# A change to a kernel

A Trainium2 kernel in Tile. Each change is traced through the code before it is run; then its result is given, and at the end why.

## The inputs

From the reference program:

~~~python
D_MODEL = 1024
BATCH = 1
SEQ = 256
DEPTH = 2
N_MIXERS = 2
POOL_WINDOWS = (2, 4, 8, 16)
N_POOL_GROUPS = len(POOL_WINDOWS)
POOL_GROUP_DIM = D_MODEL // N_POOL_GROUPS
HEAD_DIM = 64
N_HEADS = D_MODEL // HEAD_DIM
DIL_CONFIGS = ((128, 1), (512, 4), (2048, 16))
N_DIL_GROUPS = len(DIL_CONFIGS)
ATTN_WIDTH = N_HEADS * HEAD_DIM
QKV_WIDTH = N_DIL_GROUPS * 3 * ATTN_WIDTH
D_FF = 2816
MACARON_WEIGHT = 0.5
ALPHA = (2.0 * DEPTH) ** 0.25
BETA = (8.0 * DEPTH) ** -0.25
LN_EPS = 1e-5
MASK_VALUE = -1e30
kernel_name = "hybrid_pool_dilated_attn_macaron_deepnorm"
_drawn_inputs = setup_inputs
def setup_inputs(seed: int = 0) -> dict:
    key = jax.random.key(seed)
    ks = jax.random.split(key, 16)
    n_pool = (DEPTH + 1) // 2
    n_attn = DEPTH // 2
    f32 = jnp.float32
    def nrm(k, shape, scale):
        return jax.random.normal(k, shape, f32) * scale
    return {
        "x": jax.random.normal(ks[0], (BATCH, SEQ, D_MODEL), f32),
        "ffn1_w_gate": nrm(ks[1], (DEPTH, D_MODEL, D_FF), D_MODEL ** -0.5),
        "ffn1_w_up": nrm(ks[2], (DEPTH, D_MODEL, D_FF), D_MODEL ** -0.5),
        "ffn1_w_down": nrm(ks[3], (DEPTH, D_FF, D_MODEL), BETA * D_FF ** -0.5),
        "ffn2_w_gate": nrm(ks[4], (DEPTH, D_MODEL, D_FF), D_MODEL ** -0.5),
        "ffn2_w_up": nrm(ks[5], (DEPTH, D_MODEL, D_FF), D_MODEL ** -0.5),
        "ffn2_w_down": nrm(ks[6], (DEPTH, D_FF, D_MODEL), BETA * D_FF ** -0.5),
        "ln_gain": 1.0 + nrm(ks[7], (DEPTH, 3, D_MODEL), 0.02),
        "ln_bias": nrm(ks[8], (DEPTH, 3, D_MODEL), 0.02),
        "pool_w_in": nrm(ks[9], (n_pool, D_MODEL, D_MODEL), D_MODEL ** -0.5),
        "pool_w_group": nrm(ks[10], (n_pool, N_POOL_GROUPS, POOL_GROUP_DIM, POOL_GROUP_DIM),
                            POOL_GROUP_DIM ** -0.5),
        "pool_scale": 1.0 + nrm(ks[11], (n_pool, D_MODEL), 0.1),
        "pool_w_out": nrm(ks[12], (n_pool, D_MODEL, D_MODEL), BETA * D_MODEL ** -0.5),
        "attn_w_qkv": nrm(ks[13], (n_attn, D_MODEL, QKV_WIDTH), D_MODEL ** -0.5),
        "attn_w_out": nrm(ks[14], (n_attn, ATTN_WIDTH, D_MODEL), BETA * ATTN_WIDTH ** -0.5),
    }
def setup_inputs(seed=0):
    import zlib
    import numpy as np
    out = dict(_drawn_inputs(seed))
    spreads = {}
    factors = {}
    for name, (base, spread) in spreads.items():
        noise = np.random.default_rng([zlib.crc32(name.encode()), seed]).standard_normal(out[name].shape)
        drawn = base * np.exp(spread * noise) if base else spread * noise
        out[name] = jnp.asarray(drawn.astype(out[name].dtype))
    for name, factor in factors.items():
        out[name] = (out[name] * factor).astype(out[name].dtype)
    return out
~~~

## The kernel

This version passes the check below. Parts that the changes do not touch are left out, as marked.

~~~python
import math
from contextlib import ExitStack, contextmanager
import numpy as np
import concourse.bass as bass
import concourse.tile as tile
from concourse import mybir
from concourse._compat import with_exitstack
F32 = mybir.dt.float32
F32R = mybir.dt.float32r
AF = mybir.ActivationFunctionType
ALU = mybir.AluOpType
AX = mybir.AxisListType
PSUM = bass.MemoryType.PSUM
P = 128
D = 1024
S = 256
DEPTH = 2
KT = D // P
D_FF = 2816
NFF = D_FF // P
# ... lines 21 to 26 left out
LN_EPS = 1e-5
QSCALE = HEAD_DIM ** -0.5
FAR = 1e31
HALVES = (slice(0, 64), slice(64, 128))
# ... lines 31 to 55 stand in the diff
        self.kind, self.tile, self.free = kind, tile_, 0.0
# ... lines 57 to 90 stand in the diff
        j.at += 1
        self.free[engine] = start + us
        j.ready = start + us + 0.08
        if j.done:
            self.jobs.remove(j)
# ... lines 96 to 117 stand in the diff
    def _load(self, r):
        u, half = self.units[self.loads // 2], self.loads % 2
        n = u.n // 2
        start = max(r.free, self.free["sp"])
        self.nc.sync.dma_start(out=r.tile[:, :n], in_=u.src[:, half * n:(half + 1) * n])
        self.free["sp"] = start + 0.1
        self.dma = max(self.dma, start) + self.DMA_US * n / 1024
        self.landed[self.loads] = self.dma + self.LANDING_US
        self.raw_of[self.loads] = r
        r.free = None
        self.loads += 1
    def _cast(self, u, half, slot, start):
        if half == 0:
            u.slot, slot.free = slot, None
        n = u.n // 2
        raw = self.raw_of[self.casts].tile
        self.nc.scalar.copy(out=slot.tile[:, 0, half * n:(half + 1) * n], in_=raw[:, :n])
        self.free["act"] = start + self.us("act", n)
        self.cast_end[self.casts] = self.free["act"] + 0.08
        self.casts += 1
    def _sub(self, u, half, start):
        n = u.n // 2
        s = slice(half * n, (half + 1) * n)
        r = self.raw_of.pop(self.subs)
        self.nc.vector.tensor_tensor(out=u.slot.tile[:, 1, s], in0=r.tile[:, :n],
                                     in1=u.slot.tile[:, 0, s].bitcast(F32), op=ALU.subtract)
        self.free["dve"] = start + self.us("dve", n)
        r.free = u.end[half] = self.free["dve"] + 0.08
        self.subs += 1
    @staticmethod
    def us(engine, n):
        return 0.18 + n * 0.00085 if engine == "act" else 0.16 + n * 0.00104
    def act(self, n, fn):
        return ("act", self.us("act", n), fn)
# ... lines 152 to 174 stand in the diff
        return both[:, 0, :u.n], both[:, 1, :u.n]
    def release(self, u):
        u.slot.free = self.pe + self.LAG
    def product(self, us, fn):
# ... lines 179 to 184 stand in the diff
            for t in kept:
                self.until(lambda t=t: t.free is not None)
                pool.remove(t)
# ... lines 188 to 194 stand in the diff
    wpool = ctx.enter_context(tc.tile_pool(name="wpool", bufs=1))
    xpool = ctx.enter_context(tc.tile_pool(name="xpool", bufs=1))
# ... lines 197 to 203 stand in the diff
            self.tile = psum.tile([P, 512], F32, name=name)
            self.readers = []
    rings = dict(acc=[Bank(f"acc{n}") for n in range(4)], mm=[Bank(f"mm{n}") for n in range(2)],
                 tr=[Bank(f"tr{n}") for n in range(2)])
    def bank(tag):
        ring = rings[tag]
        b = ring.pop(0)
        ring.append(b)
        need(*b.readers)
        b.readers = []
        return b
# ... lines 215 to 218 left out
    def raws(pool, name, n, last=None):
        made = [Slot("raw", pool.tile([P, 1024], F32, name=f"{name}{k}")) for k in range(n)]
        for r in made:
            r.last = None if last is None else 2 * q.units.index(last) + 1
# ... lines 223 to 229 left out
    gb = lnpool.tile([P, 2, D], F32, name="gb")
    ys = [lnpool.tile([P, D], F32, name=f"y{n}") for n in range(2)]
    xs = xpool.tile([P, KT, 2 * S], F32R, name="xT")
    xh, xl = xs[:, :, :S], xs[:, :, S:]
    def split(hi, lo, src, n, scale=None):
        if scale is None:
            return [act(n, lambda: nc.scalar.copy(out=hi, in_=src)),
                    dve(n, lambda: nc.vector.tensor_tensor(out=lo, in0=src, in1=hi.bitcast(F32), op=ALU.subtract))]
# ... lines 238 to 246 stand in the diff
            nc.tensor.matmul(o, lhsT=ll, rhs=rh, start=False, stop=last)
        product(us, trace)
    def mm_wide(o, w, k, first, last):
        wh, wl = w
        def trace():
            nc.tensor.matmul(o, lhsT=wh, rhs=xs[:, k], start=first, stop=False)
            nc.tensor.matmul(o[:, S:], lhsT=wl, rhs=xh[:, k], start=False, stop=last)
# ... lines 254 to 257 left out
    def ln_params(i):
        nc.sync.dma_start(out=gb, in_=ln_p[i:i + 1].broadcast_to([P, 2, D]))
    def transpose_x(y, done, tt, b):
        ts = slice(tt * P, (tt + 1) * P)
        bs = slice(b * 4, (b + 1) * 4)
        k_ = bank("tr")
        need(done)
        tr = k_.tile.rearrange("p (k t) -> p k t", k=4)
        for k in range(4):
            c = b * 4 + k
            product(0.109, lambda: nc.tensor.transpose(tr[:, k, :], y[:, c * P:(c + 1) * P], ident))
        k_.readers.append(job(*split(xh[:, bs, ts], xl[:, bs, ts], tr, 512)))
        return k_.readers[-1]
    class LayerNorm:
        def __init__(self, y, weight, n_least):
            self.y, self.weight, self.least = y, weight, n_least
            self.stats = small.tile([P, 4, 6], F32, tag="stats", name="stats", bufs=2)
            self.pieces, self.jobs, self.at = [], [], 0
        def piece(self, b, n):
            y, weight, least, stats, a = self.y, self.weight, self.least, self.stats, b.tile[:, :n]
            s = slice(self.at, self.at + n)
            self.pieces.append(s)
            self.at = s.stop
            b.readers.append(job(dve(n, lambda: nc.vector.scalar_tensor_tensor(
                out=y[:, s], in0=y[:, s], scalar=ALPHA / weight, in1=a, op0=ALU.mult, op1=ALU.add))))
            self.jobs.append(job(*[dve(least, lambda c=c: nc.vector.bn_stats(out=stats[:, c // least, :],
                                                                              in_=y[:, c:c + least]))
                                   for c in range(s.start, s.stop, least)], after=[b.readers[-1]]))
        def end(self):
# ... lines 287 to 290 left out
            first = job(dve(50, lambda: nc.vector.bn_aggr(out=mv, in_=stats[:, :D // least])),
                        dve(1, lambda: nc.vector.tensor_scalar_add(ve, mv[:, 1:2], LN_EPS / weight ** 2)),
                        after=self.jobs)
            power = job(("pool", 0.97, lambda: nc.gpsimd.tensor_tensor(out=rstd, in0=ve, in1=neg_half, op=ALU.pow)),
                        after=[first])
            centred = []
            for s in self.pieces:
                centred.append(job(dve(s.stop - s.start + 60, lambda s=s: nc.vector.scalar_tensor_tensor(
                    out=y[:, s], in0=y[:, s], scalar=mv[:, 0:1], in1=gb[:, 0, s],
                    op0=ALU.subtract, op1=ALU.mult)), after=[first]))
            done = []
            for s in self.pieces:
                done.append(job(dve(s.stop - s.start + 60, lambda s=s: nc.vector.scalar_tensor_tensor(
                    out=y[:, s], in0=y[:, s], scalar=rstd, in1=gb[:, 1, s],
                    op0=ALU.mult, op1=ALU.add)), after=[power, *centred]))
            return done
    def finish(steps, weight, at):
        done = []
        x0 = []
        for tt in range(2):
            ln = LayerNorm(ys[tt], weight, 512)
            for n, b in enumerate(steps(tt)):
                if b is not None:
                    ln.piece(b, 512)
                if tt:
                    for half in range(2):
                        if n == at[half]:
                            x0.append(transpose_x(ys[0], done[0][half], 0, half))
            done.append(ln.end())
        return x0, [lambda b=b: transpose_x(ys[1], done[1][b], 1, b) for b in range(2)]
    def finish_last(steps, weight):
        for tt in range(2):
            ln = LayerNorm(ys[tt], weight, 512 if tt == 0 else 256)
            for b in steps(tt):
                if b is not None:
                    ln.piece(*b)
            for s, done in zip(ln.pieces, ln.end()):
                need(done)
                nc.sync.dma_start(out=out[tt * P:(tt + 1) * P, s], in_=ys[tt][:, s])
# ... lines 330 to 336 stand in the diff
        ahead = len(listed)
        listed += dn[:ahead // 2]
        for f in range(ahead, NFF):
            listed.append(gu[f])
# ... lines 341 to 343 left out
    def ffn(i, n_ln, x0, second, gu, dn, hpool):
        first, last = i == 0, i == 3
        n_major = 0 if first else N_TOKEN_MAJOR
        hT, ready = {}, {}
        n_places = N_HELD + 1
# ... lines 349 to 352 left out
        if n_major:
# ... lines 354 to 357 left out
            hmT = []
            for f in range(n_major):
                hT[f] = (hmh[:, f], hml[:, f])
            def major(tt, f):
                ts = slice(tt * P, (tt + 1) * P)
                b = bank("mm")
                ps = b.tile
# ... lines 365 to 371 stand in the diff
                    act(P, lambda: nc.scalar.activation(out=o, in_=ps[:, :P], func=AF.Silu)),
                    dve(P, lambda: nc.vector.tensor_tensor(out=o, in0=o, in1=ps[:, P:2 * P], op=ALU.mult))))
                hm_done[tt].append(b.readers[-1])
                if tt:
                    q.release(gu[f])
            def major_T(tt):
                b = bank("tr")
                tr = b.tile[:, :n_major * P]
                need(*hm_done[tt])
                for f in range(n_major):
                    fs = slice(f * P, (f + 1) * P)
                    product(0.109, lambda: nc.tensor.transpose(tr[:, fs], hm[tt][:, fs], ident))
                ts = slice(tt * P, (tt + 1) * P)
                b.readers.append(job(*split(hmh[:, :, ts], hml[:, :, ts],
                                            tr.rearrange("p (f t) -> p f t", f=n_major), n_major * P)))
                hmT.append(b.readers[-1])
            need(*x0)
# ... lines 389 to 392 left out
            need(*x1)
# ... lines 394 to 397 left out
        acc = [[bank("acc") for _ in range(2)] for _ in range(2)]
        cuts = [[512, 512], [512, 512]]
        if last:
            acc[1].append(rings["tr"][0])
            cuts[1] = [512, 256, 256]
        def down(f, tt, j):
            if j == len(acc[tt]) - 1 and tt == 1 and last and f == 0:
                need(*acc[tt][j].readers)
                acc[tt][j].readers = []
            need(ready.get(f))
            hh, hl = hT[f]
            wh, wl = q.need_unit(dn[f // 2])
# ... lines 410 to 416 stand in the diff
        done = 0
        for f in range(n_major, NFF):
            if first and f == 0:
                wh, wl = load_first()
            else:
                q.need_unit(gu[f], 1)
                wh, wl = gu[f].slot.tile[:, 0], gu[f].slot.tile[:, 1]
            whv = wh.rearrange("p (k m n) -> p k m n", k=KT, m=2)
            wlv = wl.rearrange("p (k m n) -> p k m n", k=KT, m=2)
# ... lines 426 to 432 stand in the diff
                        mm_wide(b[m].tile, (whv[:, k, m], wlv[:, k, m]), k, k == 0, k == KT - 1)
                for m in range(2):
                    b[m].readers.append(job(*join((h, up)[m], b[m].tile)))
                    jobs.append(b[m].readers[-1])
            else:
                for m in range(2):
                    b = bank("mm")
                    for k in range(KT):
                        if m == 0 and k == KT // 2:
                            q.need_unit(gu[f])
                        mm_wide(b.tile, (whv[:, k, m], wlv[:, k, m]), k, k == 0, k == KT - 1)
                        if n_major and f == n_major and (m, k) == (1, KT // 2 - 1):
                            major_T(1)
                            ready.update({g: hmT[1] for g in range(n_major)})
                    b.readers.append(job(*join((h, up)[m], b.tile), after=[ready.get(f - 2 + m)]))
                    jobs.append(b.readers[-1])
                    if m == 0:
                        jobs[0] = job(act(S, lambda h=h: nc.scalar.activation(out=h, in_=h, func=AF.Silu)),
                                      after=[jobs[0]])
                q.release(gu[f])
            if first and f == 0:
                q.release(first_unit)
                jobs[0] = job(act(S, lambda h=h: nc.scalar.activation(out=h, in_=h, func=AF.Silu)), after=[jobs[0]])
            hT[f] = places[f % n_places]
            ready[f] = job(dve(S, lambda h=h: nc.vector.tensor_tensor(out=h, in0=h, in1=up, op=ALU.mult)),
                           *split(*hT[f], h, S), after=jobs)
            if f == 6:
                ln_params(n_ln)
                if first:
                    load_x()
            while n_major <= f and done < min(f, NFF - N_HELD):
                for tt in range(2):
                    for j in range(len(acc[tt])):
                        down(done, tt, j)
                done += 1
        def steps(tt):
            for j in range(len(acc[tt])):
                for f in range(NFF - N_HELD, NFF):
                    down(f, tt, j)
                    if f < NFF - 1:
                        yield None
                yield (acc[tt][j], cuts[tt][j]) if last else acc[tt][j]
        if last:
            return finish_last(steps, 0.5)
        return finish(steps, 0.5, (N_HELD, N_HELD + 1))
    def project_out(units, lhs, lhs_done, i, early, left=(), leave=None):
        ln_params(i)
        left = list(left)
        accs = [[bank("mm") for _ in range(2)], None]
        count = 0
        def one(tt, j, k):
            nonlocal count
            ts = slice(tt * P, (tt + 1) * P)
            wh, wl = q.need_unit(units[k // 2])
# ... lines 487 to 493 stand in the diff
            while left and left[0][0] <= count:
                left.pop(0)[1]()
            return accs[tt][j] if k == KT - 1 else None
        def steps(tt):
            if tt == 0:
                for k in range(early):
                    for j in range(2):
                        yield one(0, j, k)
                if left:
                    accs[1] = [bank("acc") for _ in range(2)]
                    for k in range(N_MEANWHILE):
# ... lines 505 to 515 stand in the diff
                for j in range(2):
                    for k in range(ahead if j == 0 else 0, KT):
                        yield one(1, j, k)
        return finish(steps, 1.0, AT_PROJ)
    def pool_mixer(x0, second, w, win_unit, group_unit, pp, yp):
        yT = [(yp.tile([P, S], F32R, name=f"yTh{e}"), yp.tile([P, S], F32R, name=f"yTl{e}")) for e in range(KT)]
        uh = pp.tile([P, 2, D], F32R, name="uh")
        ul = pp.tile([P, 2, D], F32R, name="ul")
        scale = pp.tile([P, KT], F32, name="scale")
        nc.sync.dma_start(out=scale, in_=pool_scale)
        u_done = {}
        need(*x0)
        x1 = []
        for tt in range(2):
# ... lines 530 to 545 stand in the diff
        m_tiles = [(pp.tile([P, 2 * S], F32R, name=f"mh{n}"), pp.tile([P, 2 * S], F32R, name=f"ml{n}"))
                   for n in range(2)]
        y_done = [None] * KT
        win = q.need_unit(win_unit)
        gw = [t.rearrange("p (g c e) -> p g c e", g=4, c=2) for t in q.need_unit(group_unit)]
        def pooled(g):
            b = bank("mm")
            for c in range(2):
                cs = slice((2 * g + c) * P, (2 * g + c + 1) * P)
# ... lines 555 to 561 stand in the diff
            return mh, ml, b.readers[-1]
        def grouped(g, m):
            b = bank("tr")
            ps = b.tile
            need(m[2])
            for e in range(2):
# ... lines 568 to 574 stand in the diff
                k = 2 * g + e
                ops.append(split(yT[k][0], yT[k][1], ps[:, e * S:(e + 1) * S], S, scale=scale[:, k:k + 1]))
            done = job(ops[0][0], ops[1][0], ops[0][1], ops[1][1])
            b.readers.append(done)
            y_done[2 * g] = y_done[2 * g + 1] = done
        before = None
        for g in range(4):
            now = pooled(g)
            if before is not None:
# ... lines 584 to 589 left out
    def attention(x0, second, v_units, qk_units, ap, op):
# ... lines 591 to 611 left out
        left = []
        step = 0
        def stepped():
            nonlocal step
            step += 1
            while left and left[0][0] <= step:
                left.pop(0)[1]()
        def values(p, tt):
            v12 = v12s[p % 2]
            ts = slice(tt * P, (tt + 1) * P)
            b = bank("mm")
            ps = b.tile
# ... lines 624 to 630 stand in the diff
            v = ap.tile([P, 2, 2, 64], F32R, tag="v0", name="v0", bufs=4)
            ops = split(v[:, :, 0, :], v[:, :, 1, :], ps[:, :P].rearrange("p (h e) -> p h e", h=2), P)
            v0s[p, tt] = v
            for c in range(2):
                for g in range(2):
                    ops.append(act(P, lambda c=c, g=g: nc.scalar.copy(
                        out=v12[HALVES[g], tt, c],
                        in_=ps[HALVES[c], P + g * P:P + (g + 1) * P].rearrange("p (h e) -> p h e", h=2))))
            b.readers.append(job(*ops))
            v_done[p, tt] = b.readers[-1]
        def scores(p, tt, qs, ks_, qk_done):
            ts = slice(tt * P, (tt + 1) * P)
            bs = [bank("acc") for _ in range(2)]
            need(*qk_done)
            sc = [b.tile for b in bs]
            sb = sc[1].rearrange("p (h g k) -> p h g k", h=2, g=2)
            k0 = ks_[0][0]
            for h in range(2):
                o = sc[0][:, h * 256:(h + 1) * 256]
                product(0.12, lambda: nc.tensor.matmul(o, lhsT=qs[0][0][:, h, ts], rhs=k0[:, h],
                                                       start=True, stop=False))
# ... lines 652 to 658 stand in the diff
                s = ap.tile([P, 384], F32, tag="s", name="s", bufs=4)
                near = small.tile([P, 1], F32, tag="nm", name="nm", bufs=8)
                nm = small.tile([P, 1], F32, tag="nm", name="nm", bufs=8)
                total = small.tile([P, 1], F32, tag="total", name="total")
# ... lines 663 to 667 left out
                def dilated(c, r, h=h, s=s, near=near, nm=nm):
                    nc.vector.tensor_tensor_reduce(
                        out=s[r, 256:].rearrange("p (g k) -> p g k", g=2),
                        in0=dist[r, tt, 256:].rearrange("p (g k) -> p g k", g=2),
                        in1=sb[r, h, :, c * 64:(c + 1) * 64],
                        scale=_alibi(2 * p + h), scalar=near[r], op0=ALU.add, op1=ALU.min, accum_out=nm[r])
                seen = job(dve(350, nearest), *[dve(220, lambda c=c, r=r, f=dilated: f(c, r))
                                                for c, r in enumerate(HALVES)])
                for b in bs:
                    b.readers.append(seen)
                soft.append((s, job(
# ... lines 679 to 681 left out
                    dve(250, lambda s=s, inv=inv: nc.vector.tensor_scalar_mul(s, s, inv)), after=[seen])))
            return soft
        def transposed(s, s_done, tt, h, ph, ph_done):
            ts = slice(tt * P, (tt + 1) * P)
            b = bank("tr")
            need(s_done)
            tr = b.tile[:, :384].rearrange("p (n q) -> p n q", n=3)
            for n in range(3):
                product(0.109, lambda: nc.tensor.transpose(tr[:, n, :], s[:, n * P:(n + 1) * P], ident))
            b.readers.append(job(*split(ph[h][0][:, :, ts], ph[h][1][:, :, ts], tr[:, 0:2, :], 256),
                                 act(P, lambda: nc.scalar.copy(out=ph[h][2][:, tt], in_=tr[:, 2, :]))))
            ph_done.append(b.readers[-1])
        def weighted(p, ph, ph_done):
# ... lines 695 to 697 left out
            b = bank("tr")
            need(v_done[p, 0], v_done[p, 1], *ph_done)
            o = b.tile.rearrange("p (h q) -> p h q", h=2)
            for h in range(2):
                def first_group(kt, part, **flags):
                    product(0.12, lambda: nc.tensor.matmul(
                        o[:, h, :], lhsT=v0[kt][:, h].rearrange("p a e -> p (a e)"),
                        rhs=ph[h][part][:, kt, :], **flags))
# ... lines 706 to 708 left out
                for tt in range(2):
                    for c, r in enumerate(HALVES):
# ... lines 711 to 720 left out
        def leave(p, qs, ks_, qk_done):
            ph = [(ap.tile([P, 2, S], F32R, tag="ph", name="ph", bufs=3),
                   ap.tile([P, 2, S], F32R, tag="pl", name="pl", bufs=3),
                   ap.tile([P, 2, P], F32, tag="p12", name="p12", bufs=3)) for _ in range(2)]
            soft, ph_done = {}, []
            def score(tt):
                soft[tt] = scores(p, tt, qs, ks_, qk_done)
            first = [lambda tt=tt: score(tt) for tt in range(2)]
            then = [lambda tt=tt, h=h: transposed(*soft[tt][h], tt, h, ph, ph_done)
                    for tt in range(2) for h in range(2)]
            begin = step + (LATER if p == 0 else 0)
            left.extend((begin + at, do) for at, do in zip(AT_LEFT, first + then + [lambda: weighted(p, ph, ph_done)]))
# ... lines 733 to 740 left out
        for p in range(N_PAIRS):
# ... lines 742 to 744 left out
            qs, ks_, qk_done = [], [], []
            for g in range(N_GROUPS):
                u = qk_units[p][g]
                wh, wl = q.need_unit(u)
                whv = wh.rearrange("p (k m n) -> p k m n", k=KT, m=2)
                wlv = wl.rearrange("p (k m n) -> p k m n", k=KT, m=2)
                ps, joined = [], []
                for m, tag in enumerate(("mm", "acc")):
# ... lines 753 to 756 left out
                    ps.append(ap.tile([P, S], F32, tag="qk", name="qk", bufs=4))
                    joined.append(job(*join(ps[m], b.tile)))
                    b.readers.append(joined[m])
                    if m == 0:
                        if g == 0:
# ... lines 762 to 765 left out
                            qk_done.append(job(
# ... lines 767 to 769 left out
                                after=[joined[0]]))
                        else:
                            qh = ap.tile([P, S], F32R, tag="qh", name="qh", bufs=2)
                            ql = ap.tile([P, S], F32R, tag="ql", name="ql", bufs=2)
                            qk_done.append(job(*split(qh, ql, ps[0], S, scale=qscale[:, p:p + 1]),
                                               after=[joined[0]]))
# ... lines 776 to 780 left out
                ops = [act(S, lambda h=h, r=r, kb=kb, k=ps[1]: nc.scalar.copy(out=kb[0][r, h, :], in_=k[r, :]))
                       for h, r in enumerate(rows)]
                ops += [dve(S, lambda h=h, r=r, kb=kb, k=ps[1], g=g: nc.vector.tensor_tensor(
                    out=kb[1][rows[1 - h] if g == 0 else r, h, :], in0=k[r, :],
                    in1=kb[0][r, h, :].bitcast(F32), op=ALU.subtract)) for h, r in enumerate(rows)]
                qk_done.append(job(*ops, after=[joined[1]]))
                qs.append((qh, ql))
                ks_.append(kb)
            leave(p, qs, ks_, qk_done)
        while len(left) > len(AT_LAST):
            left.pop(0)[1]()
        return oT, o_done, [(at, do) for at, (_, do) in zip(AT_LAST, left)]
    first_unit = Unit(ffn_gu[0, 0], 2048, ("w",))
    first_in = {}
    def load_first():
        slot = next(s for s in q.slots if s.kind == "w")
        first_unit.slot, slot.free = slot, None
        hi, lo = slot.tile[:, 0], slot.tile[:, 1]
        raw_x, raw_w = q.raws[0:2], q.raws[2:4]
        at, chunks = 0, []
        for ks in (1, 1, 2, 2, 2):
            n = ks * 256
            r = slice(at % 1024, at % 1024 + n)
            s = slice(at, at + n)
            places = raw_x[at // 1024], raw_w[at // 1024]
# ... lines 806 to 808 left out
            q.free["sp"] += 0.9
            q.dma = max(q.dma + 2 * n / 1024 * q.DMA_US, q.free["sp"])
            at += n
            chunks.append((ks, s, rx, rw, q.dma + 2.0, places if at % 1024 == 0 else ()))
        for ks, s, rx, rw, landed, places in chunks:
            k, n = s.start // 256, s.stop - s.start
            ops = split(xh[:, k:k + ks], xl[:, k:k + ks], rx.rearrange("p (k t) -> p k t", k=ks), n)
            ops += split(hi[:, s], lo[:, s], rw, n)
            j = job(ops[0], ops[2], ops[1], ops[3], ready=landed, frees=places)
            for c in range(ks):
# ... lines 819 to 821 left out
        for tt in range(2):
# ... lines 823 to 827 left out
    p_in = [Unit(pool_in[u], 2048, ("w",)) for u in range(4)]
    win_unit, group_unit = Unit(window_c, 2048, ("w", "d")), Unit(pool_group, 2048, ("w", "d"))
    p_out = [Unit(pool_out[u], 2048, ("w", "d")) for u in range(4)]
    a_v = [[Unit(attn_v[p, n], 1536, ("w",)) for n in range(2)] for p in range(N_PAIRS)]
    a_qk = [[Unit(attn_qk[p, g], 2048, ("w",)) for g in range(N_GROUPS)] for p in range(N_PAIRS)]
    a_out = [Unit(attn_out[u], 2048, ("w",)) for u in range(4)]
    q.units = gd[0][2][1:] + p_in + [win_unit, group_unit] + p_out + gd[1][2] + gd[2][2]
    for p in range(N_PAIRS):
# ... lines 836 to 841 stand in the diff
        return sctx, sctx.enter_context(tc.tile_pool(name=name, bufs=1, reuse_waits="tile", **kw))
    for r in q.raws[:4]:
        r.free = None
    dctx, dpool = scope("dpool")
# ... lines 846 to 849 left out
    x0, second = ffn(0, 0, None, None, *gd[0][:2], hpool)
    hctx.close()
    q.retire(more)
    rctx.close()
# ... lines 854 to 860 stand in the diff
    x0, second = project_out(p_out, lhs, lhs_done, 1, 6)
    yctx.close()
    hctx, hpool = scope("hpool", "right")
# ... lines 864 to 874 left out
    lhs, lhs_done, left = attention(x0, second, a_v, a_qk, ap, op)
    last = []
    def leave():
        actx.close()
        for name in ("dpool", "rawx"):
            last.append(scope(name))
        blocks(last[0][1], "d", 3)
        raws(last[1][1], "rawx", N_RAW_MORE)
    x0, second = project_out(a_out, lhs, lhs_done, 4, 7, left, leave)
    octx.close()
    hctx, hpool = scope("hpool", "right")
# ... lines 886 to 891 stand in the diff
    t = _order()
    ident = np.eye(P, dtype=np.float32)
    gap = np.abs(t[:, None] - t[None, :]).astype(np.float64)
# ... lines 895 to 899 left out
    for n in range(4):
        r, at, tt = slice(n * 64, (n + 1) * 64), HALVES[n % 2], n // 2
        dist[at, tt, :256] = near[r]
        for g, d in ((1, 4), (2, 16)):
            same = (t[r, None] - t[None, r]) % d == 0
            step = 2.0 ** (-8.0 * g / N_GROUPS)
            dist[at, tt, 192 + g * 64:256 + g * 64] = np.where(same, gap[r, r] * step, FAR)
    window = np.zeros((4, S, S), np.float32)
    for g, w in enumerate(POOL_WINDOWS):
# ... lines 909 to 913 left out
def _rows_in_pairs(w):
    lead, (k, n) = w.shape[:-2], w.shape[-2:]
    w = w.reshape(*lead, k // 256, 2, P, n)
    return np.ascontiguousarray(np.swapaxes(w, -3, -2)).reshape(*lead, k // 256, P, 2 * n)
def _layout(a):
    order = _order()
    x = np.ascontiguousarray(np.asarray(a["x"]).reshape(S, D)[order])
    gu, dn = [], []
    for i in range(DEPTH):
        for n in ("ffn1", "ffn2"):
            two = np.stack([a[f"{n}_w_gate"][i], a[f"{n}_w_up"][i]])
            two = two.reshape(2, KT, P, NFF, P).transpose(3, 2, 1, 0, 4)
            gu.append(two.reshape(NFF, P, KT * 2 * P))
            dn.append(_rows_in_pairs(a[f"{n}_w_down"][i]))
    ln = np.stack([a["ln_gain"].reshape(DEPTH * 3, D), a["ln_bias"].reshape(DEPTH * 3, D)], axis=1)
    group = a["pool_w_group"][0].reshape(4, 2, P, 256).transpose(2, 0, 1, 3).reshape(P, 2048)
    scale = a["pool_scale"][0].reshape(KT, P).T
    qkv = a["attn_w_qkv"][0].reshape(KT, P, N_GROUPS, 3, N_PAIRS, P)
    qk = qkv[:, :, :, :2].transpose(4, 2, 1, 0, 3, 5).reshape(N_PAIRS, N_GROUPS, P, KT * 2 * P)
    v = qkv[:, :, :, 2].reshape(2, 4, P, N_GROUPS, N_PAIRS, P).transpose(4, 0, 2, 1, 3, 5)
    v = v.reshape(N_PAIRS, 2, P, 4 * N_GROUPS * P)
    x_t = x.T.reshape(KT, P, S).transpose(1, 0, 2).reshape(P, KT * S)
# ... lines 936 to 938 left out
_NAMES = ["x", "x_t", "ffn_gu", "ffn_d", "ln_p", "pool_in", "pool_group", "pool_scale", "pool_out",
          "attn_qk", "attn_v", "attn_out", "ident", "dist", "qscale", "window"]
def kernel(**inputs):
    import concourse.bacc as _bacc
    from concourse.bass_utils import run_bass_kernel_spmd as _run
    nc = _bacc.Bacc("TRN2", target_bir_lowering=False, num_devices=1)
    arrays, args = {}, []
    for name, a in zip(_NAMES, _layout({k: np.asarray(v) for k, v in inputs.items()})):
# ... lines 947 to 954 stand in the diff
    return result
~~~

## The check

Each version is built for the chip and then run in the instruction-level simulator with its race detector on. The run must end, and the outputs must be finite and agree with the reference within bounds. A version can fail by a data race, a semaphore race, a deadlock, NaN or inf, wrong values, a read of memory that it has not written, or a refusal by the build. The simulator fills memory that was never written with NaN and refuses most reads of bytes that still belong to an earlier tile. Tile gives a tile its slot at its first write; tiles of one tag take their slots in the order in which the code first writes them, while other ready work may be reordered; a deadlock over slots is found when the kernel is built.

## Change 1, to the kernel above

~~~diff
--- before.py
+++ after.py
@@ -31,25 +31,40 @@
 N_TOKEN_MAJOR = 3
 N_HELD = 6
 AT_PROJ = (KT, KT + 1)
-AT_LEFT = (6, 11, 19, 22, 28, 31, 41)
+AT_LEFT = (8, 13, 20, 23, 29, 32, 42)
 LATER = 12
 N_MEANWHILE = 4
 AT_LAST = (4, 6, 10, 11, 12, 13, 15)
 N_RAW = 5
 N_RAW_MORE = 3
+N_REHEARSALS = 3
 def _alibi(h):
     return 2.0 ** (-8.0 * (h + 1) / (N_GROUPS * N_HEADS))
+class Blank:
+    def __getattr__(self, name):
+        return self
+    def __call__(self, *args, **kwargs):
+        return self
+    __getitem__ = __call__
+    def __enter__(self):
+        return self
+    def __exit__(self, *exc):
+        return False
 class Job:
-    def __init__(self, ops, ready, after, frees):
+    def __init__(self, ops, ready, after, frees, due):
         self.ops, self.at, self.ready, self.after, self.frees = ops, 0, ready, after, frees
+        self.due, self.needed = due, math.inf
     @property
     def done(self):
         return self.at == len(self.ops)
+    @property
+    def left(self):
+        return sum(us + 0.08 for _, us, _ in self.ops[self.at:])
 class Unit:
     def __init__(self, src, n, prefer):
         self.src, self.n, self.prefer = src, n, prefer
         self.slot = None
-        self.split = 0
+        self.due, self.needed = [math.inf] * 2, [math.inf] * 2
         self.end = [None, None]
 class Slot:
     def __init__(self, kind, tile_):
@@ -57,34 +72,47 @@
         self.last = None
 class Order:
     DMA_US, LANDING_US, LAG = 1.6, 2.8, 0.2
-    def __init__(self, nc):
+    def __init__(self, nc, rehearsed):
         self.nc = nc
-        self.pe = 0.0
+        self.pe = self.work = 0.0
         self.free = dict(act=0.0, dve=0.0, pool=0.0, sp=0.0)
-        self.jobs = []
+        self.jobs, self.all_jobs = [], []
+        self.job_due = rehearsed[0] if rehearsed else {}
         self.raws, self.slots = [], []
         self.units = []
         self.loads = self.casts = self.subs = 0
         self.landed, self.cast_end = {}, {}
         self.raw_of = {}
         self.dma = 0.0
+    def dues(self):
+        for j in reversed(self.all_jobs):
+            for a in j.after:
+                a.needed = min(a.needed, j.needed - sum(us + 0.08 for _, us, _ in j.ops))
+        return {n: j.needed for n, j in enumerate(self.all_jobs)}, [u.needed for u in self.units]
     def _next(self):
-        best = None
-        soon = {}
+        queues, stalled = {}, self.pe - self.work
         for j in self.jobs:
-            engine, us, fn = j.ops[j.at]
             if any(not a.done for a in j.after):
                 continue
+            engine, us, fn = j.ops[j.at]
             start = max([self.free[engine], j.ready] + [a.ready for a in j.after])
-            soon[engine] = min(soon.get(engine, 1e9), start)
-            if best is None or start < best[0]:
-                best = (start, 0, lambda j=j, start=start: self._job(j, start))
-        for start, engine, us, fn in self._weights():
-            if engine in soon and soon[engine] < start + 0.4 * us:
-                continue
-            if best is None or start < best[0]:
-                best = (start, 1, fn)
-        return best
+            queues.setdefault(engine, []).append(
+                (start, us, j.due + stalled - j.left, lambda j=j, start=start: self._job(j, start)))
+        for engine, *c in self._weights():
+            queues.setdefault(engine, []).append(tuple(c))
+        best = None
+        for c in queues.values():
+            soon = min(start for start, *_ in c)
+            first = min((o for o in c if o[0] <= soon + 0.02), key=lambda o: (o[2], o[0]))
+            end = first[0] + first[1]
+            late = [o for o in c if o[0] < end and o[2] < min(end, first[2])]
+            if late:
+                o = min(late, key=lambda o: o[2])
+                if o[0] + o[1] < first[2]:
+                    first = o
+            if best is None or first[0] < best[0]:
+                best = first
+        return best and (best[0], best[3])
     def _job(self, j, start):
         engine, us, fn = j.ops[j.at]
         fn()
@@ -96,22 +124,25 @@
             for place in j.frees:
                 place.free = j.ready
     def _weights(self):
+        stalled = self.pe - self.work
         if self.loads < 2 * len(self.units):
             raws = [r for r in self.raws if r.free is not None and (r.last is None or self.loads <= r.last)]
             if raws:
                 r = min(raws, key=lambda r: r.free)
-                yield max(r.free, self.free["sp"]), "sp", 0.1, lambda r=r: self._load(r)
+                yield "sp", max(r.free, self.free["sp"]), 0.1, 0.0, lambda r=r: self._load(r)
         if self.casts < self.loads:
             u, half = self.units[self.casts // 2], self.casts % 2
             slot = u.slot or self._slot(u)
             if slot is not None:
                 start = max(self.free["act"], self.landed[self.casts], slot.free if half == 0 else 0.0)
-                yield start, "act", self.us("act", u.n // 2), lambda u=u, half=half, slot=slot, start=start: self._cast(
+                us = self.us("act", u.n // 2)
+                yield "act", start, us, u.due[half] + stalled - us - self.us("dve", u.n // 2) - 0.2, lambda: self._cast(
                     u, half, slot, start)
         if self.subs < self.casts:
-            u, half = self.units[self.subs // 2], self.subs % 2
-            start = max(self.free["dve"], self.cast_end[self.subs])
-            yield start, "dve", self.us("dve", u.n // 2), lambda u=u, half=half, start=start: self._sub(u, half, start)
+            v, part = self.units[self.subs // 2], self.subs % 2
+            begin = max(self.free["dve"], self.cast_end[self.subs])
+            us = self.us("dve", v.n // 2)
+            yield "dve", begin, us, v.due[part] + stalled - us - 0.1, lambda: self._sub(v, part, begin)
     def _slot(self, u):
         free = [s for s in self.slots if s.free is not None and s.kind in u.prefer]
         return min(free, key=lambda s: (u.prefer.index(s.kind), s.free)) if free else None
@@ -152,23 +183,28 @@
     def dve(self, n, fn):
         return ("dve", self.us("dve", n), fn)
     def job(self, *ops, after=(), ready=None, frees=()):
-        j = Job(ops, self.pe + self.LAG if ready is None else ready, [a for a in after if a is not None], frees)
+        j = Job(ops, self.pe + self.LAG if ready is None else ready, [a for a in after if a is not None], frees,
+                self.job_due.get(len(self.all_jobs), self.work + 20))
+        self.all_jobs.append(j)
         self.jobs.append(j)
         return j
     def advance(self, to):
         while (b := self._next()) is not None and b[0] <= to:
-            b[2]()
+            b[1]()
     def until(self, done):
         while not done():
             b = self._next()
             assert b is not None, "nothing left to trace"
-            b[2]()
+            b[1]()
     def need(self, *jobs):
         for j in jobs:
             if j is not None:
+                j.needed = min(j.needed, self.work)
                 self.until(lambda: j.done)
                 self.pe = max(self.pe, j.ready)
     def need_unit(self, u, halves=2):
+        for half in range(halves):
+            u.needed[half] = min(u.needed[half], self.work)
         self.until(lambda: u.end[halves - 1] is not None)
         self.pe = max(self.pe, u.end[halves - 1])
         both = u.slot.tile
@@ -179,6 +215,7 @@
         self.advance(self.pe)
         fn()
         self.pe += us
+        self.work += us
     def retire(self, things):
         for pool in (self.raws, self.slots):
             kept = [t for t in pool if t in things]
@@ -188,7 +225,7 @@
 @with_exitstack
 def tile_trunk(ctx: ExitStack, tc: tile.TileContext, x, x_t, ffn_gu, ffn_d, ln_p, pool_in, pool_group,
                pool_scale, pool_out, attn_qk, attn_v, attn_out, ident_c, dist_c, qscale_c,
-               window_c, out):
+               window_c, out, rehearsed=None):
     nc = tc.nc
     ctx.enter_context(tc.manual_schedule())
     const = ctx.enter_context(tc.tile_pool(name="const", bufs=1))
@@ -197,7 +234,7 @@
     lnpool = ctx.enter_context(tc.tile_pool(name="lnpool", bufs=1))
     small = ctx.enter_context(tc.tile_pool(name="small", bufs=4))
     psum = ctx.enter_context(tc.tile_pool(name="psum", bufs=1, space=PSUM))
-    q = Order(nc)
+    q = Order(nc, rehearsed)
     act, dve, job, need, product = q.act, q.dve, q.job, q.need, q.product
     class Bank:
         def __init__(self, name):
@@ -238,9 +275,9 @@
         return [act(n, lambda: nc.scalar.activation(out=hi, in_=src, func=AF.Copy, scale=scale)),
                 dve(n, lambda: nc.vector.scalar_tensor_tensor(out=lo, in0=src, scalar=scale, in1=hi.bitcast(F32),
                                                               op0=ALU.mult, op1=ALU.subtract))]
-    def mm3(o, lhs, rhs, first, last):
+    def mm3(o, n, lhs, rhs, first, last):
         (lh, ll), (rh, rl) = lhs, rhs
-        us = 3 * (math.prod(o.shape[1:]) / 2400 + 0.0137)
+        us = 3 * (n / 2400 + 0.0137)
         def trace():
             nc.tensor.matmul(o, lhsT=lh, rhs=rh, start=first, stop=False)
             nc.tensor.matmul(o, lhsT=lh, rhs=rl, start=False, stop=False)
@@ -330,7 +367,7 @@
     def gu_unit(i, f):
         return Unit(ffn_gu[i, f], 2048, ("w", "d"))
     def d_unit(i, f):
-        return Unit(ffn_d[i, f], 2048, ("d",) if f > (NFF - N_HELD) // 2 - 1 else ("d", "w"))
+        return Unit(ffn_d[i, f], 2048, ("d",) if f > (NFF - N_HELD) // 2 - 1 and i < 3 else ("d", "w"))
     def ffn_units(i):
         gu, dn = [gu_unit(i, f) for f in range(NFF)], [d_unit(i, f) for f in range(NFF // 2)]
         listed = list(gu[:N_TOKEN_MAJOR + 1]) if i else list(gu[:2])
@@ -365,7 +402,7 @@
                 wh, wl = q.need_unit(gu[f])
                 for k in range(KT):
                     ks = slice(k * 256, (k + 1) * 256)
-                    mm3(ps[:, :256], (xh[:, k, ts], xl[:, k, ts]), (wh[:, ks], wl[:, ks]),
+                    mm3(ps[:, :256], 256, (xh[:, k, ts], xl[:, k, ts]), (wh[:, ks], wl[:, ks]),
                         k == 0, k == KT - 1)
                 o = hm[tt][:, f * P:(f + 1) * P]
                 b.readers.append(job(
@@ -410,7 +447,7 @@
             ts = slice(tt * P, (tt + 1) * P)
             n = cuts[tt][j]
             at = (f % 2) * D + sum(cuts[tt][:j])
-            mm3(acc[tt][j].tile[:, :n], (hh[:, ts], hl[:, ts]), (wh[:, at:at + n], wl[:, at:at + n]),
+            mm3(acc[tt][j].tile[:, :n], n, (hh[:, ts], hl[:, ts]), (wh[:, at:at + n], wl[:, at:at + n]),
                 f == 0, f == NFF - 1)
             if f % 2 and tt == 1 and j == len(acc[tt]) - 1:
                 q.release(dn[f // 2])
@@ -426,7 +463,7 @@
             h = hs[f % 2]
             jobs = []
             if first and f == 0:
-                b = [bank("mm") for _ in range(2)]
+                b = [bank("tr") for _ in range(2)]
                 for k in range(KT):
                     need(first_in[k])
                     for m in range(2):
@@ -487,7 +524,7 @@
             need(lhs_done[k])
             lh, ll = lhs[k]
             s = slice((k % 2) * D + j * 512, (k % 2) * D + (j + 1) * 512)
-            mm3(accs[tt][j].tile, (lh[:, ts], ll[:, ts]), (wh[:, s], wl[:, s]), k == 0, k == KT - 1)
+            mm3(accs[tt][j].tile, 512, (lh[:, ts], ll[:, ts]), (wh[:, s], wl[:, s]), k == 0, k == KT - 1)
             if tt == 1 and j == 1 and k % 2:
                 q.release(units[k // 2])
             count += 1
@@ -505,11 +542,11 @@
                         yield one(1, 0, k)
                     while left:
                         left.pop(0)[1]()
+                    q.until(lambda: all(j.done for j in lhs_done))
+                    leave()
                 for j in range(2):
                     for k in range(early, KT):
                         yield one(0, j, k)
-                if leave is not None:
-                    leave()
             else:
                 ahead = N_MEANWHILE if accs[1] else 0
                 accs[1] = accs[1] or [bank("acc") for _ in range(2)]
@@ -530,16 +567,18 @@
             ts = slice(tt * P, (tt + 1) * P)
             acc = [bank("acc") for _ in range(2)]
             need(*x1)
-            for k in range(KT):
+            kj = [(k, j) for k in range(KT) for j in range(2)] if tt == 0 else [
+                (k, j) for j in range(2) for k in range(KT)]
+            for k, j in kj:
                 wh, wl = q.need_unit(w[k // 2])
-                for j in range(2):
-                    s = slice((k % 2) * D + j * 512, (k % 2) * D + (j + 1) * 512)
-                    mm3(acc[j].tile, (xh[:, k, ts], xl[:, k, ts]), (wh[:, s], wl[:, s]), k == 0, k == KT - 1)
-                if tt == 0 and k in (5, 6):
+                s = slice((k % 2) * D + j * 512, (k % 2) * D + (j + 1) * 512)
+                mm3(acc[j].tile, 512, (xh[:, k, ts], xl[:, k, ts]), (wh[:, s], wl[:, s]), k == 0, k == KT - 1)
+                if tt == 0 and j == 1 and k in (5, 6):
                     x1.append(second[k - 5]())
-                if tt == 1 and k % 2:
+                if tt == 1 and j == 1 and k % 2:
                     q.release(w[k // 2])
-            for j in range(2):
+                if k < KT - 1:
+                    continue
                 s = slice(j * 512, (j + 1) * 512)
                 u_done[tt, j] = job(*split(uh[:, tt, s], ul[:, tt, s], acc[j].tile, 512))
                 acc[j].readers.append(u_done[tt, j])
@@ -555,7 +594,7 @@
                 for tt in range(2):
                     need(u_done[tt, g // 2])
                     ws = slice((4 * tt + g) * S, (4 * tt + g + 1) * S)
-                    mm3(b.tile[:, c * S:(c + 1) * S], (uh[:, tt, cs], ul[:, tt, cs]),
+                    mm3(b.tile[:, c * S:(c + 1) * S], S, (uh[:, tt, cs], ul[:, tt, cs]),
                         (win[0][:, ws], win[1][:, ws]), tt == 0, tt == 1)
             mh, ml = m_tiles[g % 2]
             b.readers.append(job(*split(mh, ml, b.tile, 512)))
@@ -568,7 +607,7 @@
                 es = slice(e * P, (e + 1) * P)
                 for c in range(2):
                     cs = slice(c * S, (c + 1) * S)
-                    mm3(ps[:, e * S:(e + 1) * S], (gw[0][:, g, c, es], gw[1][:, g, c, es]),
+                    mm3(ps[:, e * S:(e + 1) * S], S, (gw[0][:, g, c, es], gw[1][:, g, c, es]),
                         (m[0][:, cs], m[1][:, cs]), c == 0, c == 1)
             ops = []
             for e in range(2):
@@ -624,7 +663,7 @@
             for k in range(KT):
                 wh, wl = q.need_unit(v_units[p][k // 4])
                 ks = slice((k % 4) * 384, (k % 4 + 1) * 384)
-                mm3(ps[:, :384], (xh[:, k, ts], xl[:, k, ts]), (wh[:, ks], wl[:, ks]), k == 0, k == KT - 1)
+                mm3(ps[:, :384], 384, (xh[:, k, ts], xl[:, k, ts]), (wh[:, ks], wl[:, ks]), k == 0, k == KT - 1)
                 if tt == 1 and k % 4 == 3:
                     q.release(v_units[p][k // 4])
                 stepped()
@@ -652,7 +691,7 @@
                 product(0.12, lambda: nc.tensor.matmul(o, lhsT=qs[0][1][:, h, ts], rhs=k0[:, h],
                                                        start=False, stop=True))
             for g in (1, 2):
-                mm3(sb[:, :, g - 1, :], (qs[g][0][:, ts], qs[g][1][:, ts]),
+                mm3(sb[:, :, g - 1, :], 256, (qs[g][0][:, ts], qs[g][1][:, ts]),
                     tuple(t[:, :, ts] for t in ks_[g]), True, True)
             soft = []
             for h in range(2):
@@ -836,6 +875,8 @@
         q.units += a_v[p] if p > 1 else (a_v[0] + a_v[1] if p == 0 else [])
         q.units += a_qk[p]
     q.units += a_out + gd[3][2]
+    for u, due in zip(q.units, rehearsed[1] if rehearsed else ()):
+        u.due = due
     def scope(name, side=None):
         sctx = ExitStack()
         kw = dict(side=side) if side else {}
@@ -854,7 +895,7 @@
     yctx, yp = scope("yp", "right")
     pctx, pp = scope("pp")
     lhs, lhs_done = pool_mixer(x0, second, p_in, win_unit, group_unit, pp, yp)
-    need(*lhs_done)
+    q.until(lambda: all(j.done for j in lhs_done))
     pctx.close()
     rctx, rpool = scope("rawx")
     more = raws(rpool, "rawx", N_RAW_MORE, a_v[1][0])
@@ -886,6 +927,7 @@
     ffn(3, 5, x0, second, *gd[3][:2], hpool)
     for c in (hctx, last[1][0], last[0][0]):
         c.close()
+    return q.dues()
 def _order():
     return np.arange(S).reshape(16, 4, 4).transpose(2, 1, 0).reshape(-1)
 def _constants():
@@ -947,8 +989,11 @@
         arrays[f"in_{name}_dram"] = a
         args.append(nc.dram_tensor(f"in_{name}_dram", a.shape, mybir.dt.from_np(a.dtype), kind="ExternalInput").ap())
     args.append(nc.dram_tensor("out_dram", (S, D), F32, kind="ExternalOutput").ap())
+    rehearsed = None
+    for _ in range(N_REHEARSALS):
+        rehearsed = tile_trunk(Blank(), *[Blank()] * len(args), rehearsed)
     with tile.TileContext(nc) as tc:
-        tile_trunk(tc, *args)
+        tile_trunk(tc, *args, rehearsed)
     got = _run(nc, [arrays], core_ids=[0]).results[0]["out_dram"]
     result = np.empty((1, S, D), got.dtype)
     result[0, _order()] = got
~~~

### Trace

1. The hunks in order.
- Constants: `AT_LEFT` shifts to (8, 13, 20, 23, 29, 32, 42); `N_REHEARSALS = 3`; class `Blank`; `Job` gains `due`, `needed`, `left`; `Unit` loses `split`.
- `Order`: `dues()`, and a `_next` that picks per engine by due time. This alters the trace order on act, dve, pool, sp.
- `_weights`: new tuple order; the sub branch uses the names `v, part, begin`.
- `job`, `need`, `need_unit`, `product`: bookkeeping of `work`; `advance` and `until` call `b[1]`.
- `tile_trunk` takes `rehearsed`; `mm3` takes `n`, with eight call sites updated.
- `d_unit`: the late down units of `i == 3` may take "w" slots.
- First `f` of the first ffn: PSUM ring "tr" replaces "mm".
- `project_out`: `leave()` moves ahead of the remaining matmuls; this touches pools `ap`, `dpool`, `rawx`.
- `pool_mixer`: loop order `kj`; `u_done` jobs move into the loop; `need(*lhs_done)` becomes `q.until`.
- `kernel`: three dry runs with `Blank`, then the real trace.

2. What orders instructions? No `then_inc` or `wait_ge` is printed. Tile derives dependencies from the order of tracing, so the test is whether every writer is traced before its reader, and every reader before the next overwrite. The times in `Order` only choose among eligible operations.

3. Does `Blank` survive the dry run? `both[:, 0, :u.n]` goes to `__getitem__`, pools to `__enter__`, and `__exit__` returns False. `o.shape` arithmetic is gone from `mm3`. The call `tile_trunk(Blank(), *[Blank()] * len(args), rehearsed)` gives 16 inputs plus `out`, 17 arguments, matching `x` to `out`. `if t in things` compares `Slot` objects. Lines 215 to 218, 223 to 229 and other parts are left out and cannot be checked for arithmetic on tiles.

4. Closures in `_weights`. The old `_next` also consumed the whole generator before calling, and bound defaults. The new cast lambda reads `u, half, slot, start` late. The load branch sets `raws` and `r`; the sub branch sets `v, part, begin, us`. The cast's four names therefore keep their values. `us` is reassigned, but it is evaluated into the tuple at the yield. Each tuple is (engine, start, us, due, fn), and `c` becomes (start, us, due, fn), so `best[3]` is the function.

5. Infinite dues. In the first dry run `u.due` is inf; `o[2] < min(end, first[2])` is False for inf, and no inf minus inf arises because `stalled` and `left` are finite. A job never needed gets inf from `dues()` and runs last among ties, but `need` forces it through `until`. `_next` returns a candidate whenever any queue is non-empty, so the assert fires only when nothing is eligible.

6. Does the new priority break an order between jobs that the old earliest-start rule gave for free? This is the main suspicion.
- LayerNorm: the stats jobs carry `after=[b.readers[-1]]`, `first` has `after=self.jobs`, `centred` has `after=[first]`, `done` has `after=[power, *centred]`. The chain is complete. The next `piece` on `y` follows `transpose_x`, which calls `need(done)`.
- `ln_params` overwrites `gb`: in `ffn` at `f == 6`, after `need(*x1)`; at the head of `project_out`, after the mixer has consumed `xh` of both token halves. The lines that call `need` on `x1` in attention are left out.
- `h = hs[f % 2]`: the gate join has `after=[ready.get(f - 2)]`, and `ready[f-2]` holds the last reads of that `h`. The `up` join has `after=[ready.get(f - 1)]`, whose first operation reads `up`. For f = 1 of the first ffn these are None and `ready[0]`.
- `places[f % 7]`: `ready[f]` overwrites `hT[f-7]`. `down` runs while `done < min(f, 16)`, so `down(f-7)` is traced at trip f-6. At f = 21 the place belongs to f = 14, consumed at trip 15.
- `m_tiles[g % 2]`: `pooled(2)` creates the job that overwrites `mh0`; by the printed `before` test, `grouped(0)` follows `pooled(1)` and is traced at once through `product`.
- `v12s[p % 2]`: `values(p+2)` against `weighted(p)` depends on step counts in lines 733 to 744, left out. The last offset moves by one step, 41 to 42.

7. Tags with few slots. A pair's scores sit at offsets 8 and 13 and read `qh`/`ql` (bufs=2, g = 1, 2) on TensorE, traced immediately. The next pair's `qh` is a job created after its g = 1 matmuls; `values` steps 8 per call. The exact step at which that job is created is in left-out lines. Tag "s" has four tiles per pair and bufs=4; the next pair's `s` writes come at its offset 8, after this pair's transposes at 20 to 32 provided a pair spans more than 24 steps, or 36 for p = 0 with `LATER`. The old offsets required 31 - 6 = 25 and 37, so the margin grows by one.

8. Ring "tr" at f = 0. `bank("tr")` twice returns tr0, tr1, each [128, 512] fp32, one 2 KiB bank, the same shape as "mm". `x0` is None in the first ffn and nothing has used them. `b[m].readers.append(join)` is kept, and the next `bank("tr")` calls `need(*b.readers)`. Each bank has its own group with `start=first` at k = 0. The ring returns to its original order after two rotations.

9. The early `leave()`. It runs only under `if left:`; the pool mixer's call passes `left=()` and `leave=None`, so None is never called. Before it, all `left` entries are popped: scores, transposes, `weighted(7)`. Is any job touching `ap` still untraced at `actx.close()`? `weighted` calls `need(v_done..., *ph_done)`; `transposed` calls `need(s_done)`, which is after `seen`; `scores` calls `need(*qk_done)`, each after its `joined`. The output jobs are covered by `q.until(lambda: all(j.done for j in lhs_done))`. After the close, `one` reads `lhs` (from `op`, closed later by `octx.close()`) and "w" slots only.

10. `pool_mixer` loop. For tt = 0: (0,0), (0,1) … (7,0), (7,1); `second[0]`, `second[1]` at (5,1), (6,1) write `xh[:, bs, 128:256]`, while tt = 0 reads columns 0:128. `u_done[0,0]` is made at (7,0) after the stop matmul, `u_done[0,1]` at (7,1). For tt = 1, `need(*x1)` comes first; j = 0 runs k = 0..7, then j = 1 releases `w[0]` to `w[3]` at k = 1, 3, 5, 7, each after its last read. Are four units held at once feasible? The old code also held all four from the end of tt = 0. The reassigned `s` is passed by value into `split`.

11. `d_unit`. For i = 3, units 8 to 10 may take "w" or "d". Both kinds already serve 2048-wide units; the count of "w" slots is left out, so a shortage for a later `gu` unit cannot be counted. A "w" slot is taken only when no "d" slot is free.

12. `q.until` before `pctx.close()` traces the same jobs as `need` and only omits the `pe` advance.

13. Weighing. No printed line shows an unordered access, an early read or an illegal operand. The riskiest new access is the reuse of `ap`'s bytes by `dpool` and `rawx` after the earlier `leave()`, closed by the `q.until` on `lhs_done` and `reuse_waits="tile"`. The remaining risk lies in job orders within left-out attention lines under the new priority rule, and in slot order for tagged tiles. The forecast is a pass.

Verdict before the run: it passes the check (chance of passing: 66 in 100).

### Result

The version read memory that it had not written, or went out of bounds.

~~~text
RuntimeError: Attempt to read data for sbuf tensor hml_8037 (id: 540) accessed memory that's potentially conflicting with
  - oTh5_4994 (line 630, id: 154)
~~~

## Trying a fix

The message says that `hml` (id 540) was read where its bytes still count as `oTh5` (id 154, allocated at line 630). `major_T` fills `hml` in two token halves, by two jobs, `hmT[0]` and `hmT[1]`. `ready.update({g: hmT[1] for g in range(n_major)})` keeps only the second, so `down(0, 0, j)` needs `hmT[1]` and then reads columns that `hmT[0]` writes. The old `_next` traced the earlier job first by its start. The new one sorts by due time, and `hmT[0]` is charged only when its "tr" bank is next reused, so it can be traced after the read. The repair can make the need of `hmT[1]` cover `hmT[0]`. `after=hmT` does so for every reader, and lets `dues` pass the due time on. The other printed two-part results are needed in full or chained.

~~~diff
--- before.py
+++ after.py
@@ -421,5 +421,6 @@
                 ts = slice(tt * P, (tt + 1) * P)
                 b.readers.append(job(*split(hmh[:, :, ts], hml[:, :, ts],
-                                            tr.rearrange("p (f t) -> p f t", f=n_major), n_major * P)))
+                                            tr.rearrange("p (f t) -> p f t", f=n_major), n_major * P),
+                                    after=hmT))
                 hmT.append(b.readers[-1])
             need(*x0)
~~~

`job` copies `after` before `hmT.append` runs, so the first half waits on nothing and the second on the first; no cycle arises. Every `down` of the token-major units then follows both writes of `hml` and `hmh`. No tile or space is added. The new due times shift the order of other jobs in three ffns, and a fault in left-out lines could surface, but the build and the simulation had already come as far as the last ffn. Chance of passing: 85 in 100.

The patched version passed the check.

The run confirms that chaining the two halves cures the fault; the patched version was not run on a chip. `after` orders only the tracing: the first operation of `hmT[1]` is now traced after the last of `hmT[0]`. The try charges `hmT[0]` when its "tr" bank is reused. In the last ffn `finish_last` transposes nothing. One "tr" bank is taken there as an accumulator, but it is not the bank that `hmT[0]` reads. So that charge likely never comes in time; this rests partly on left-out lines. The patch binds only this pair of jobs; for orders that rest on left-out lines there is only the passing run.

## Why change 1 failed

The rule that decides the case comes from the code: the order of tracing decides what a read sees, and a job is sure to be traced before a reader only through `need`, `after` or `until`. No printed line bound `hmT[0]` to its readers. Before the change the earliest start alone likely protected them.

A chip would be harmed too (not run), because the matmul would take stale bytes as the low part.

The trace in hindsight. Step 6 asked the right question, "Does the new priority break an order between jobs that the old earliest-start rule gave for free?", but never visited `major_T`, `hmT` or `ready.update({g: hmT[1] ...})`. It checked when `down` reads `places[f % 7]`, not who writes `hT[0]` to `hT[2]`.

Step 5 held the clue: "A job never needed gets inf from `dues()` and runs last among ties, but `need` forces it through `until`". A job that is never needed has no `need` to force it. Step 13's "No printed line shows an unordered access, an early read or an illegal operand" was therefore false.

A smaller error:
- Step 12: `q.until` does not omit only the `pe` advance. It also omits the `needed` mark that the new `need` sets, and `dues()` hands that mark on.

To carry over. When a change alters the priority rule of a trace-time scheduler, list every queued job and confirm that each reader of its output reaches it through `need`, `after` or `until`. Look first where several jobs fill one tile and only the last is recorded as its readiness.
